# A change to a kernel

A Trainium2 kernel in Tile. Each change is traced through the code before it is run; then its result is given, and at the end why.

## The inputs

From the reference program:

~~~python
D_MODEL = 1024
BATCH = 1
SEQ = 512
DEPTH = 1
DEC_BATCH = 1
DEC_SEQ = 1024
PAST_LEN = 128
D_FF = 2816
MIX_WIDTH = D_MODEL
RG_WIDTH = D_MODEL // 4
RG_HEADS = 4
RG_BW = RG_WIDTH // RG_HEADS
RG_C = 8.0
CONV_W = 4
CONV_LEFT = 2
ATT_HEADS = 4
HEAD_DIM = D_MODEL // 16
ATT_WIDTH = ATT_HEADS * 2 * HEAD_DIM
F_WIDTH = MIX_WIDTH - RG_WIDTH - ATT_WIDTH
F_GROUPS = 4
F_GW = F_WIDTH // F_GROUPS
Q_BLOCK = 128
SPLITS = [RG_WIDTH, 2 * RG_WIDTH, 2 * RG_WIDTH + ATT_WIDTH, 2 * RG_WIDTH + 2 * ATT_WIDTH, 2 * RG_WIDTH + 3 * ATT_WIDTH]
V_OFF = 2 * RG_WIDTH + 2 * ATT_WIDTH
IN_WIDTH = 2 * RG_WIDTH + 3 * ATT_WIDTH + F_WIDTH
ALPHA = (2.0 * DEPTH) ** 0.25
BETA = (8.0 * DEPTH) ** -0.25
LN_EPS = 1e-5
NORM_EPS = 1e-5
kernel_name = 'hymba_rglru_diffattn_fnet_macaron_encoder'
~~~

The reference program's inputs, by name, type and shape:

~~~text
x_prompt: float32 [1, 512, 1024]
x_sample: float32 [1, 1024, 1024]
ln_g: float32 [1, 3, 1024]
ln_b: float32 [1, 3, 1024]
ffn1_wg: float32 [1, 1024, 2816]
ffn1_wu: float32 [1, 1024, 2816]
ffn1_wd: float32 [1, 2816, 1024]
ffn2_wg: float32 [1, 1024, 2816]
ffn2_wu: float32 [1, 1024, 2816]
ffn2_wd: float32 [1, 2816, 1024]
w_in: float32 [1, 1024, 2304]
conv_w: float32 [1, 4, 256]
conv_b: float32 [1, 256]
rg_wa: float32 [1, 2, 4, 64, 64]
rg_ba: float32 [1, 2, 256]
rg_wx: float32 [1, 2, 4, 64, 64]
rg_bx: float32 [1, 2, 256]
rg_lambda: float32 [1, 2, 256]
lambda_qk: float32 [1, 4, 64]
subln_g: float32 [1, 128]
w_out: float32 [1, 1024, 1024]
~~~

## The kernel

This version passes the check below.

~~~python
import math
from contextlib import ExitStack
import numpy as np
import concourse.bacc as bacc
import concourse.bass as bass
import concourse.tile as tile
from concourse import mybir
from concourse.bass_utils import run_bass_kernel_spmd
from concourse.masks import make_identity
dt = mybir.dt
F32, F32R, F16 = dt.float32, dt.float32r, dt.float16
AF = mybir.ActivationFunctionType
ALU = mybir.AluOpType
PSUM = bass.MemoryType.PSUM
DRAM = bass.MemoryType.DRAM
P = 128
D = 1024
KD = D // P
FF = 2816
CH = 512
SEQS = (512, 1024)
RG, HEADS, HD = 256, 4, 64
ATT = HEADS * 2 * HD
FW, FGW = 256, 64
ALPHA = 2.0 ** 0.25
EPS = 1e-5
LAM_INIT = 0.8 - 0.6 * math.exp(0.0)
OFF_Q, OFF_K, OFF_V, OFF_F = 2 * RG, 2 * RG + ATT, 2 * RG + 2 * ATT, 2 * RG + 3 * ATT
PASSES = ((0, 0), (0, 1), (1, 0))
DIST0 = 896
NCH, TPC = 3, CH // P
CHUNKS = ((0, 0), (1, 0), (1, CH))
SLOTS = {"xt": 3, "w": 5, "a": 14, "r": 2, "b": 3}
BANKS = {"mm": 4, "big": 2}
SQ_SCALE = 2.0 ** 64
def f32(ap):
    return ap.bitcast(F32)
class Kernel:
    def __init__(self, tc, ins, outs):
        self.tc, self.nc, self.ins, self.outs = tc, tc.nc, ins, outs
    def slot(self, tag, shape, dtype=F32):
        return self.pool.tile([P] + shape, dtype, tag=tag, name=tag, bufs=SLOTS[tag])
    def psum(self, tag, shape):
        return self.ps.tile([P] + shape, F32, tag=tag, name=tag, bufs=BANKS[tag])
    def tiny(self, tag, shape):
        return self.small.tile([P] + shape, F32, tag=tag, name=tag)
    def split(self, hi, lo, src):
        self.nc.scalar.copy(hi, src)
        self.nc.vector.tensor_sub(lo, src, f32(hi))
    def mm3(self, out, lhs, rhs, first, last):
        for n, (l, r) in enumerate(PASSES):
            self.nc.tensor.matmul(out, lhs(l), rhs(r), start=first and n == 0, stop=last and n == 2)
    def weights(self, src):
        _, a, b = src.shape
        raw = self.slot("r", [a, b])
        self.nc.sync.dma_start(raw, src)
        w = self.slot("w", [2, a, b], F32R)
        self.split(w[:, 0], w[:, 1], raw)
        return w
    def transposed(self, xt, col, x):
        ps = self.psum("big", [KD, P])
        for k in range(KD):
            self.nc.tensor.transpose(ps[:, k, :], x[:, k * P:(k + 1) * P], self.ident)
        self.split(xt[:, 0, :, col:col + P], xt[:, 1, :, col:col + P], ps)
    def load_rows(self, src, c):
        xs = []
        for t in range(TPC):
            x = self.slot("a", [D])
            self.nc.sync.dma_start(x, src[t * P:(t + 1) * P, :])
            xs.append(x)
        return xs
    def to_columns(self, rows):
        xt = self.slot("xt", [2, KD, CH], F32R)
        for t, x in enumerate(rows):
            self.transposed(xt, t * P, x)
        return xt
    def ln_params(self, i):
        p = self.slot("w", [2, D])
        for j, n in enumerate(("ln_g", "ln_b")):
            self.nc.sync.dma_start(p[:, j, :], self.ins[n][0][i:i + 1, :].to_broadcast([P, D]))
        return p
    def layer_norm(self, a, params, dst):
        nc = self.nc
        st = self.tiny("st", [2, 6])
        for i in range(2):
            nc.vector.bn_stats(st[:, i, :], a[:, i * CH:(i + 1) * CH])
        mv = self.tiny("mv", [2])
        nc.vector.bn_aggr(mv, st)
        rs = self.tiny("rs", [3])
        nc.vector.tensor_scalar_add(rs[:, 1:2], mv[:, 1:2], EPS / ALPHA ** 2)
        nc.gpsimd.tensor_tensor(rs[:, 0:1], rs[:, 1:2], self.mhalf[:, 0:1], op=ALU.pow)
        nc.vector.tensor_scalar(rs[:, 2:3], mv[:, 0:1], -1.0, rs[:, 0:1], op0=ALU.mult, op1=ALU.mult)
        nc.scalar.activation(a, a, AF.Identity, scale=rs[:, 0:1], bias=rs[:, 2:3])
        nc.vector.tensor_mul(a, a, params[:, 0, :])
        nc.gpsimd.tensor_add(a, a, params[:, 1, :])
        if dst is not None:
            nc.sync.dma_start(dst, a)
    def ffn(self, n, xts, accs, which, dsts, then):
        nc = self.nc
        wg, wu, wd = (self.ins[f"ffn{n}_{w}"][0] for w in ("wg", "wu", "wd"))
        def up(c, ws):
            pg, pu = self.psum("mm", [CH]), self.psum("mm", [CH])
            for pp, w in zip((pg, pu), ws):
                for k in range(KD):
                    self.mm3(pp, lambda l: w[:, l, k, :], lambda r: xts[c][:, r, k, :], k == 0, k == KD - 1)
            h = self.slot("b", [CH])
            nc.scalar.activation(h, pg, AF.Silu)
            nc.vector.tensor_mul(h, h, pu)
            ht = self.slot("a", [2, CH], F32R)
            self.split(ht[:, 0], ht[:, 1], h)
            return ht
        def down(c, ht, w):
            for t in range(TPC):
                pd = self.psum("big", [D])
                for dh in range(2):
                    sl = slice(dh * CH, (dh + 1) * CH)
                    self.mm3(pd[:, sl], lambda l: ht[:, l, t * P:(t + 1) * P], lambda r: w[:, r, 0, sl], True, True)
                nc.vector.scalar_tensor_tensor(accs[c][t], pd, 0.5 / ALPHA, accs[c][t], op0=ALU.mult, op1=ALU.add)
        C = len(dsts)
        for f0 in range(0, FF, P):
            ws = [self.weights(w[:, f0:f0 + P].rearrange("(k p) f -> p k f", p=P)) for w in (wg, wu)]
            w = self.weights(wd[f0:f0 + P, None, :])
            if f0 < FF - P:
                pending = None
                for c in range(C):
                    if callable(xts[c]):
                        xts[c] = xts[c]()
                    ht = up(c, ws)
                    if pending:
                        down(*pending, w)
                    pending = c, ht
                down(*pending, w)
            else:
                params = self.ln_params(which)
                for c in range(C):
                    down(c, up(c, ws), w)
                    for t in range(TPC):
                        self.layer_norm(accs[c][t], params, dsts[c][t * P:(t + 1) * P, :])
                    then(c)
    def project(self, xts):
        nc = self.nc
        w_in = self.ins["w_in"][0]
        def block(off):
            w = self.weights(w_in[:, off:off + P].rearrange("(k p) f -> p k f", p=P))
            for c in range(NCH):
                ps = self.psum("mm", [CH])
                for k in range(KD):
                    self.mm3(ps, lambda l: w[:, l, k, :], lambda r: xts[c][:, r, k, :], k == 0, k == KD - 1)
                q, c0 = CHUNKS[c]
                yield q, slice(c0, c0 + CH), ps
        def plain(name, off):
            for j in range(2):
                for q, sl, ps in block(off + j * P):
                    e = self.slot("b", [CH])
                    nc.scalar.copy(e, ps)
                    nc.sync.dma_start(self.scr[name, q][j, :, sl], e)
        plain("rx", 0)
        plain("rg", RG)
        for h in range(HEADS):
            sc = HD ** -0.5 * 2.0 ** (2 * (h + 1))
            for j, off in enumerate((OFF_Q, OFF_K)):
                for q, sl, ps in block(off + h * P):
                    e = [self.slot("b", [CH], F32R) for _ in range(2)]
                    if j == 0:
                        nc.scalar.mul(e[0], ps, sc)
                        nc.vector.scalar_tensor_tensor(e[1], ps, sc, f32(e[0]), op0=ALU.mult, op1=ALU.subtract)
                    else:
                        self.split(e[0], e[1], ps)
                    for l in range(2):
                        nc.sync.dma_start(f32(self.scr["qk", q, h, j])[l, :, sl], f32(e[l]))
        for j in range(2):
            off = OFF_V + j * 2 * P
            ws = [self.weights(w_in[i * CH:(i + 1) * CH, off:off + 2 * P].rearrange("(k p) f -> p k f", p=P)) for i in range(2)]
            for c in range(NCH):
                q, c0 = CHUNKS[c]
                for t in range(TPC):
                    ps = self.psum("mm", [CH])[:, :2 * P]
                    for k in range(KD):
                        self.mm3(ps, lambda l: xts[c][:, l, k, t * P:(t + 1) * P], lambda r: ws[k // 4][:, r, k % 4, :],
                                 k == 0, k == KD - 1)
                    e = self.slot("b", [2, 2 * P], F32R)
                    self.split(e[:, 0], e[:, 1], ps)
                    nc.sync.dma_start(f32(self.scr["v", q])[c0 // P + t, :, :, j * 2 * P:(j + 1) * 2 * P], f32(e))
        plain("f", OFF_F)
    def rglru_consts(self):
        nc, ins, c = self.nc, self.ins, self.consts
        self.cw = c.tile([P, 4, 2], F32, name="cw")
        self.cb = c.tile([P, 2], F32, name="cb")
        self.ba = c.tile([P, 2, 2, 2], F32, name="ba")
        v = c.tile([P, 6, 4], F32, name="softplus")
        lam = v[:, 5].rearrange("p (a b) -> p a b", a=2)
        for cb in range(2):
            s = slice(cb * P, (cb + 1) * P)
            nc.sync.dma_start(self.cw[:, :, cb], ins["conv_w"][0][:, s].rearrange("j p -> p j"))
            nc.sync.dma_start(self.cb[:, cb:cb + 1], ins["conv_b"][0][s, None])
            for g, n in enumerate(("rg_ba", "rg_bx")):
                nc.sync.dma_start(self.ba[:, :, g, cb], ins[n][0][:, s].rearrange("d p -> p d"))
            nc.sync.dma_start(lam[:, :, cb], ins["rg_lambda"][0][:, s].rearrange("d p -> p d"))
        l4, z, e, s2, poly = v[:, 5], v[:, 0], v[:, 1], v[:, 2], v[:, 3]
        nc.vector.tensor_scalar(z, l4, -1.0, None, op0=ALU.mult)
        nc.vector.tensor_tensor(e, z, l4, op=ALU.min)
        nc.scalar.activation(e, e, AF.Exp)
        nc.vector.tensor_scalar_add(s2, e, 2.0)
        nc.vector.reciprocal(s2, s2)
        nc.vector.tensor_mul(e, e, s2)
        nc.vector.tensor_mul(s2, e, e)
        nc.vector.memset(poly, 1.0 / 17)
        for k in range(15, 0, -2):
            nc.vector.tensor_mul(poly, poly, s2)
            nc.vector.tensor_scalar_add(poly, poly, 1.0 / k)
        nc.vector.tensor_mul(poly, poly, e)
        nc.vector.tensor_scalar(z, z, 0.0, None, op0=ALU.max)
        nc.vector.scalar_tensor_tensor(z, poly, 2.0, z, op0=ALU.mult, op1=ALU.add)
        self.cl = c.tile([P, 2, 2, 2], F32, name="cl")
        for j in range(2):
            nc.vector.tensor_scalar(self.cl[:, j].rearrange("p a b -> p (a b)"), z, (-8.0, 8.0)[j], None, op0=ALU.mult)
    def rglru_gates(self):
        nc = self.nc
        gw = [self.slot("a", [2, 2, 2, P], F32R) for _ in range(2)]
        raw = self.slot("r", [2, 2, 2, P])
        nc.vector.memset(raw, 0.0)
        for g, n in enumerate(("rg_wa", "rg_wx")):
            for hf in range(2):
                for d in range(2):
                    s = slice(hf * HD, (hf + 1) * HD)
                    nc.sync.dma_start(raw[s, d, g, :, s], self.ins[n][0][d, hf::2].rearrange("c i j -> i c j"))
        self.split(gw[0], gw[1], raw)
        return gw
    def rglru(self, q, S, gw):
        nc = self.nc
        nch = S // CH
        for cb in range(2):
            rx = self.slot("a", [S])
            nc.sync.dma_start(rx, self.scr["rx", q][cb])
            xc = self.slot("a", [S])
            nc.vector.tensor_scalar(xc, rx, self.cw[:, 2, cb:cb + 1], self.cb[:, cb:cb + 1], op0=ALU.mult, op1=ALU.add)
            for j, o in ((0, -2), (1, -1), (3, 1)):
                d, s = slice(max(0, -o), S - max(0, o)), slice(max(0, o), S + min(0, o))
                nc.vector.scalar_tensor_tensor(xc[:, d], rx[:, s], self.cw[:, j, cb:cb + 1], xc[:, d], op0=ALU.mult, op1=ALU.add)
            xs = []
            for c in range(nch):
                x = self.slot("a", [2, CH], F32R)
                self.split(x[:, 0], x[:, 1], xc[:, c * CH:(c + 1) * CH])
                xs.append(x)
            hs = []
            for d in range(2):
                gates = []
                for g in range(2):
                    o = self.slot("a", [S])
                    for c in range(nch):
                        ps = self.psum("mm", [CH])
                        self.mm3(ps, lambda l: gw[l][:, d, g, cb, :], lambda r: xs[c][:, r], True, True)
                        nc.scalar.activation(o[:, c * CH:(c + 1) * CH], ps, AF.Sigmoid, bias=self.ba[:, d, g, cb:cb + 1])
                    gates.append(o)
                r, i = gates
                a, m = self.slot("a", [S]), self.slot("a", [S])
                nc.scalar.activation(a, r, AF.Exp, scale=self.cl[:, 0, d, cb:cb + 1])
                nc.scalar.activation(r, r, AF.Tanh, scale=self.cl[:, 1, d, cb:cb + 1])
                nc.vector.tensor_mul(m, a, a)
                nc.vector.scalar_tensor_tensor(m, m, 1.0, r, op0=ALU.add, op1=ALU.mult)
                nc.scalar.activation(m, m, AF.Sqrt, scale=SQ_SCALE)
                nc.vector.scalar_tensor_tensor(i, i, SQ_SCALE ** -0.5, xc, op0=ALU.mult, op1=ALU.mult)
                nc.vector.tensor_mul(i, i, m)
                if d == 0:
                    nc.vector.tensor_tensor_scan(m, a, i, 0.0, op0=ALU.mult, op1=ALU.add)
                else:
                    nc.vector.tensor_tensor_scan(m[:, ::-1], a[:, ::-1], i[:, ::-1], 0.0, op0=ALU.mult, op1=ALU.add)
                hs.append(m)
            nc.vector.tensor_add(hs[0], hs[0], hs[1])
            g = self.slot("a", [S])
            nc.sync.dma_start(g, self.scr["rg", q][cb])
            nc.scalar.activation(g, g, AF.Gelu_apprx_tanh)
            nc.vector.tensor_mul(g, g, hs[0])
            for c in range(nch):
                sl = slice(c * CH, (c + 1) * CH)
                y = self.slot("a", [2, CH], F32R)
                self.split(y[:, 0], y[:, 1], g[:, sl])
                nc.sync.dma_start(f32(self.scr["y", q, cb])[:, :, sl].rearrange("a p s -> p a s"), f32(y))
    def attention_consts(self):
        nc, c = self.nc, self.consts
        lq = self.slot("b", [4, HD])
        nc.sync.dma_start(lq.rearrange("p a b -> p (a b)"),
                          self.ins["lambda_qk"][0].rearrange("a b -> (a b)")[None, :].to_broadcast([P, 4 * HD]))
        nc.vector.tensor_mul(lq[:, 0::2, :], lq[:, 0::2, :], lq[:, 1::2, :])
        self.lam = c.tile([P, 4], F32, name="lam")
        sm, self.nlam, self.subg = self.lam[:, 0:2], self.lam[:, 2:3], self.lam[:, 3:4]
        nc.vector.tensor_reduce(sm, lq[:, 0::2, :], axis=mybir.AxisListType.X, op=ALU.add)
        nc.scalar.activation(sm, sm, AF.Exp)
        nc.vector.tensor_sub(self.nlam, sm[:, 1:2], sm[:, 0:1])
        nc.vector.tensor_scalar_add(self.nlam, self.nlam, -LAM_INIT)
        nc.sync.dma_start(self.subg, self.ins["subln_g"][0][:, None])
        nc.vector.tensor_scalar(self.subg, self.subg, 1.0 - LAM_INIT, None, op0=ALU.mult)
    def distances(self):
        nc = self.nc
        t, d = (self.slot("a", [DIST0 + SEQS[1]], F16) for _ in range(2))
        nc.gpsimd.iota(t, pattern=[[-1, DIST0 + SEQS[1]]], base=DIST0, channel_multiplier=1, allow_small_or_imprecise_dtypes=True)
        nc.vector.scalar_tensor_tensor(d, t, -1.0, t, op0=ALU.mult, op1=ALU.min)
        return d
    def attention(self, q, S, h, dist):
        nc = self.nc
        NB, JQ = S // P, CH // P
        slope = 2.0 ** (-2 * (h + 1))
        pack = self.slot("xt", [8, S], F32R)
        qs, kd, vv = pack[:, 0:2], pack[:, 2:6].rearrange("p (a c) s -> p a c s", a=2), pack[:, 6:8].rearrange("p a (b e) -> p a b e", e=P)
        for i in range(2):
            s = slice(i * HD, (i + 1) * HD)
            nc.sync.dma_start(f32(qs[s]), f32(self.scr["qk", q, h, 0])[i].rearrange("(c p) s -> p c s", p=HD))
            for hl in range(2):
                nc.sync.dma_start(f32(kd[s, hl]), f32(self.scr["qk", q, h, 1])[hl].rearrange("(c p) s -> p c s", p=HD))
        for hl in range(2):
            nc.sync.dma_start(f32(vv[:, hl]), f32(self.scr["v", q])[:, :, hl, h * P:(h + 1) * P].rearrange("t p e -> p t e"))
        for qc in range(S // CH):
            wt = self.slot("xt", [2, NB, CH], F32R)
            zz = self.tiny("zz", [JQ, 2])
            for j in range(JQ):
                qb = qc * JQ + j
                sb = [self.slot("a", [S]) for _ in range(2)]
                mx = self.tiny("mx", [6])
                for c in range(2):
                    ps = self.psum("big", [S])
                    for kc in range(S // CH):
                        sl = slice(kc * CH, (kc + 1) * CH)
                        for hl in range(2):
                            nc.tensor.matmul(ps[:, sl], qs[:, c, qb * P:(qb + 1) * P], kd[:, hl, c, sl],
                                             start=hl == 0, stop=hl == 1)
                    x0 = DIST0 - P * qb
                    nc.vector.tensor_tensor_reduce(sb[c], ps, dist[:, x0:x0 + S], op0=ALU.add, op1=ALU.max,
                                                   scale=1.0, scalar=-3.0e38, accum_out=mx[:, c:c + 1])
                    nc.vector.tensor_scalar(mx[:, 2 + c:3 + c], mx[:, c:c + 1], -slope, None, op0=ALU.mult)
                    nc.scalar.activation(sb[c], sb[c], AF.Exp, scale=slope, bias=mx[:, 2 + c:3 + c],
                                         accum_out=zz[:, j, c:c + 1])
                nc.vector.reciprocal(mx[:, 4:5], zz[:, j, 1:2])
                nc.vector.tensor_scalar(mx[:, 5:6], mx[:, 4:5], zz[:, j, 0:1], self.nlam, op0=ALU.mult, op1=ALU.mult)
                nc.vector.scalar_tensor_tensor(sb[0], sb[1], mx[:, 5:6], sb[0], op0=ALU.mult, op1=ALU.add)
                ps = self.psum("big", [NB, P])
                for kb in range(NB):
                    nc.tensor.transpose(ps[:, kb, :], sb[0][:, kb * P:(kb + 1) * P], self.ident)
                sl = slice(j * P, (j + 1) * P)
                self.split(wt[:, 0, :, sl], wt[:, 1, :, sl], ps)
            po = self.psum("mm", [CH])
            for kb in range(NB):
                self.mm3(po, lambda l: vv[:, l, kb, :], lambda r: wt[:, r, kb, :], kb == 0, kb == NB - 1)
            o = self.slot("b", [CH])
            nc.scalar.copy(o, po)
            sq = self.slot("r", [CH])
            nc.gpsimd.tensor_mul(sq, o, o)
            pn = self.psum("mm", [CH])
            for j in range(JQ):
                nc.tensor.matmul(pn[:, j:j + 1], sq[:, j * P:(j + 1) * P], self.ones, start=True, stop=True)
            ms = self.tiny("ms", [2, JQ])
            nc.vector.scalar_tensor_tensor(ms[:, 0], zz[:, :, 0], EPS, zz[:, :, 0], op0=ALU.mult, op1=ALU.mult)
            nc.vector.scalar_tensor_tensor(ms[:, 0], pn[:, 0:JQ], 1.0 / P, ms[:, 0], op0=ALU.mult, op1=ALU.add)
            nc.gpsimd.tensor_tensor(ms[:, 1], ms[:, 0], self.mhalf[:, 0:JQ], op=ALU.pow)
            pb = self.psum("mm", [CH])
            for j in range(JQ):
                nc.tensor.transpose(pb[:, j * P:(j + 1) * P], ms[:, 1, j:j + 1].to_broadcast([P, P]), self.ident)
            nc.vector.scalar_tensor_tensor(o, o, self.subg, pb, op0=ALU.mult, op1=ALU.mult)
            y = [self.slot("b", [CH], F32R) for _ in range(2)]
            self.split(y[0], y[1], o)
            for l in range(2):
                nc.sync.dma_start(f32(self.scr["y", q, 2 + h])[l, :, qc * CH:(qc + 1) * CH], f32(y[l]))
    def fnet(self, q, S):
        nc = self.nc
        H = S // 2
        NS = H // P
        ct = self.slot("r", [2, 2 * P], F32R)
        nc.gpsimd.dma_start(ct, self.ins["chan"][q].rearrange("a p n -> p a n"))
        abs_ = []
        for cb in range(2):
            f, fp = self.slot("a", [S]), self.slot("a", [2, H])
            nc.sync.dma_start(f, self.scr["f", q][cb])
            nc.vector.tensor_add(fp[:, 0], f[:, :H], f[:, H:])
            nc.vector.tensor_sub(fp[:, 1], f[:, :H], f[:, H:])
            fs = self.slot("w", [2, 2, H], F32R)
            self.split(fs[:, 0], fs[:, 1], fp)
            ab = [self.slot("w", [NS, 2, 2 * P], F32R) for _ in range(2)]
            for s in range(NS):
                ps = self.psum("mm", [2, 2 * P])
                for m in range(2):
                    self.mm3(ps[:, m, :], lambda l: fs[:, l, m, s * P:(s + 1) * P], lambda r: ct[:, r, :], True, True)
                self.split(ab[0][:, s], ab[1][:, s], ps)
            abs_.append(ab)
        ys = [[self.slot("a", [S], F32R) for _ in range(2)] for _ in range(2)]
        tab = self.ins[f"dft{q}"]
        for m in range(2):
            pss = [self.psum("mm", [CH]) for _ in range(2)]
            for cs in range(2):
                for s in range(NS):
                    t = [self.slot("b", [H], F32R) for _ in range(2)]
                    for l in range(2):
                        nc.gpsimd.dma_start(t[l], tab[m, cs, l, s * P:(s + 1) * P, :])
                    for cb in range(2):
                        self.mm3(pss[cb][:, :H], lambda l: abs_[cb][l][:, s, m, cs * P:(cs + 1) * P], lambda r: t[r],
                                 cs == 0 and s == 0, cs == 1 and s == NS - 1)
            for cb in range(2):
                self.split(ys[cb][0][:, m::2], ys[cb][1][:, m::2], pss[cb][:, :H])
        for cb in range(2):
            for l in range(2):
                nc.sync.dma_start(f32(self.scr["y", q, 6 + cb])[l], f32(ys[cb][l]))
    def out_proj(self, c, src, dst, params):
        nc = self.nc
        w_out = self.ins["w_out"][0]
        q, c0 = CHUNKS[c]
        yt = self.slot("xt", [2, KD, CH], F32R)
        for e in range(KD):
            nc.sync.dma_start(f32(yt[:, :, e, :]), f32(self.scr["y", q, e])[:, :, c0:c0 + CH].rearrange("a p s -> p a s"))
        accs = self.load_rows(src, c)
        for dq in range(4):
            sl = slice(dq * 2 * P, (dq + 1) * 2 * P)
            ws = [self.weights(w_out[i * CH:(i + 1) * CH, sl].rearrange("(k p) f -> p k f", p=P)) for i in range(2)]
            for t in range(TPC):
                ps = self.psum("mm", [CH])[:, :2 * P]
                for e in range(KD):
                    self.mm3(ps, lambda l: yt[:, l, e, t * P:(t + 1) * P], lambda r: ws[e // 4][:, r, e % 4, :], e == 0, e == KD - 1)
                nc.vector.scalar_tensor_tensor(accs[t][:, sl], ps, 1.0 / ALPHA, accs[t][:, sl], op0=ALU.mult, op1=ALU.add)
                if dq == 3:
                    self.layer_norm(accs[t], params, None)
        return accs
    def run(self):
        tc, nc, ins = self.tc, self.nc, self.ins
        with ExitStack() as ctx:
            self.consts = c = ctx.enter_context(tc.tile_pool(name="consts", bufs=1))
            self.small = ctx.enter_context(tc.tile_pool(name="small", bufs=4))
            dram = ctx.enter_context(tc.tile_pool(name="dram", bufs=1, space=DRAM))
            self.ps = ctx.enter_context(tc.tile_pool(name="ps", bufs=1, space=PSUM))
            self.pool = ctx.enter_context(tc.tile_pool(name="slots", bufs=1))
            self.ident = c.tile([P, P], F32, name="ident")
            make_identity(nc, self.ident)
            self.mhalf = c.tile([P, 4], F32, name="mhalf")
            nc.vector.memset(self.mhalf, -0.5)
            self.ones = c.tile([P, 1], F32, name="ones")
            nc.vector.memset(self.ones, 1.0)
            self.scr = {}
            for q, S in enumerate(SEQS):
                for n in ("rx", "rg", "f"):
                    self.scr[n, q] = dram.tile([2, P, S], F32, name=f"{n}_{q}")
                for h in range(HEADS):
                    for j in range(2):
                        self.scr["qk", q, h, j] = dram.tile([2, P, S], F32R, name=f"qk{q}{h}{j}")
                self.scr["v", q] = dram.tile([S // P, P, 2, ATT], F32R, name=f"v_{q}")
                for e in range(KD):
                    self.scr["y", q, e] = dram.tile([2, P, S], F32R, name=f"y{q}{e}")
            x1 = [dram.tile([CH, D], F32, name=f"x1_{i}") for i in range(NCH)]
            xs = [(ins["x_prompt"], ins["x_sample"])[q][0][c0:c0 + CH, :] for q, c0 in CHUNKS]
            outs = [self.outs[q][0][c0:c0 + CH, :] for q, c0 in CHUNKS]
            self.rglru_consts()
            accs = [self.load_rows(x, i) for i, x in enumerate(xs)]
            xts = [lambda r=r: self.to_columns(r) for r in accs]
            nxt = {}
            def then(i):
                nxt[i] = self.to_columns(accs[i])
            self.ffn(1, xts, accs, 0, x1, then)
            self.project([nxt[i] for i in range(NCH)])
            gw = self.rglru_gates()
            for q, S in enumerate(SEQS):
                self.rglru(q, S, gw)
            self.attention_consts()
            dist = self.distances()
            for h in range(HEADS):
                self.attention(0, SEQS[0], h, dist)
            for q, S in enumerate(SEQS):
                self.fnet(q, S)
            accs = []
            for h in range(HEADS):
                self.attention(1, SEQS[1], h, dist)
                if h == 1:
                    params = self.ln_params(1)
                    accs.append(self.out_proj(0, x1[0], None, params))
            for i in range(1, NCH):
                accs.append(self.out_proj(i, x1[i], None, params))
            xts = [lambda r=r: self.to_columns(r) for r in accs]
            self.ffn(2, xts, accs, 2, outs, lambda i: None)
def _r12(x):
    b = np.asarray(x, np.float32).view(np.uint32).astype(np.uint64)
    b = (b + 0x7FF + ((b >> 12) & 1)) & 0xFFFFF000
    return b.astype(np.uint32).view(np.float32)
def _hi_lo(x):
    hi = _r12(x.astype(np.float32))
    return np.stack([hi, _r12(x - hi)])
def _tables():
    out = {}
    chan = []
    for q, S in enumerate(SEQS):
        s = np.arange(S // 2)[:, None]
        t = []
        for m in range(2):
            ang = 2 * np.pi * ((s * (2 * np.arange(S // 2)[None, :] + m)) % S) / S
            t.append(np.stack([_hi_lo(np.cos(ang)), _hi_lo(-np.sin(ang))]))
        out[f"dft{q}"] = np.ascontiguousarray(np.stack(t).astype(np.float32))
        c = np.arange(FGW)
        ang = 2 * np.pi * ((c[:, None] * c[None, :]) % FGW) / FGW
        m = np.zeros((P, 2, 2, FGW))
        for g in range(2):
            for i, w in enumerate((np.cos(ang), np.sin(ang))):
                m[g * FGW:(g + 1) * FGW, i, g, :] = w / math.sqrt(S * FGW)
        chan.append(_hi_lo(m.reshape(P, 2 * P)))
    out["chan"] = np.ascontiguousarray(np.stack(chan).astype(np.float32))
    return out
def kernel(**inputs):
    nc = bacc.Bacc("TRN2", target_bir_lowering=False, num_devices=1)
    arrays, ins = {}, {}
    for name, a in {**inputs, **_tables()}.items():
        a = np.ascontiguousarray(a)
        arrays[f"in_{name}"] = a
        ins[name] = nc.dram_tensor(f"in_{name}", a.shape, dt.from_np(a.dtype), kind="ExternalInput").ap()
    outs = [nc.dram_tensor(f"out_{i}", (1, S, D), F32, kind="ExternalOutput").ap() for i, S in enumerate(SEQS)]
    with tile.TileContext(nc) as tc:
        Kernel(tc, ins, outs).run()
    r = run_bass_kernel_spmd(nc, [arrays], core_ids=[0])
    return tuple(r.results[0][f"out_{i}"] for i in range(2))
~~~

## The check

Each version is built for the chip and then run in the instruction-level simulator with its race detector on. The run must end, and the outputs must be finite and agree with the reference within bounds. A version can fail by a data race, a semaphore race, a deadlock, NaN or inf, wrong values, a read of memory that it has not written, or a refusal by the build. The simulator fills memory that was never written with NaN and refuses most reads of bytes that still belong to an earlier tile. Tile gives a tile its slot at its first write; tiles of one tag take their slots in the order in which the code first writes them, while other ready work may be reordered; a deadlock over slots is found when the kernel is built. The race detector takes semaphore waits and drains, with what follows from them, as order. Queue order serves between TensorE's matmuls and transposes, except in the row-tile case below; on another engine it does not order a compute instruction's write after an earlier compute instruction's read, whatever the distance. It also counts as data races, when nothing orders them, two engines on one PSUM bank and 32-partition quadrant, reads included; two matmuls from different row tiles of one tiling mode into one bank and quadrant; and two Pool instructions in which different Q7 cores both read or both write the same 16 partitions, the cores being counted from each operand's start partition. A wait on an engine's compute instruction covers its earlier compute instructions. Most reads of SBUF or PSUM bytes last written under another tensor's name are refused, padding included.

## Change 1, to the kernel above

~~~diff
--- before.py
+++ after.py
@@ -1,5 +1,6 @@
 import math
 from contextlib import ExitStack
+from itertools import chain
 import numpy as np
 import concourse.bacc as bacc
 import concourse.bass as bass
@@ -31,10 +32,19 @@
 NCH, TPC = 3, CH // P
 CHUNKS = ((0, 0), (1, 0), (1, CH))
 SLOTS = {"xt": 3, "w": 5, "a": 14, "r": 2, "b": 3}
-BANKS = {"mm": 4, "big": 2}
+BANKS = {"big": 3, "mm": 2}
 SQ_SCALE = 2.0 ** 64
 def f32(ap):
     return ap.bitcast(F32)
+def run(steps):
+    for _ in steps:
+        pass
+def along(steps, others, after, each):
+    for n, _ in enumerate(steps):
+        if n >= after:
+            for _ in range(each):
+                next(others, None)
+    run(others)
 class Kernel:
     def __init__(self, tc, ins, outs):
         self.tc, self.nc, self.ins, self.outs = tc, tc.nc, ins, outs
@@ -99,13 +109,13 @@
         nc = self.nc
         wg, wu, wd = (self.ins[f"ffn{n}_{w}"][0] for w in ("wg", "wu", "wd"))
         def up(c, ws):
-            pg, pu = self.psum("mm", [CH]), self.psum("mm", [CH])
-            for pp, w in zip((pg, pu), ws):
+            ps = self.psum("big", [2, CH])
+            for i, w in enumerate(ws):
                 for k in range(KD):
-                    self.mm3(pp, lambda l: w[:, l, k, :], lambda r: xts[c][:, r, k, :], k == 0, k == KD - 1)
+                    self.mm3(ps[:, i, :], lambda l: w[:, l, k, :], lambda r: xts[c][:, r, k, :], k == 0, k == KD - 1)
             h = self.slot("b", [CH])
-            nc.scalar.activation(h, pg, AF.Silu)
-            nc.vector.tensor_mul(h, h, pu)
+            nc.scalar.activation(h, ps[:, 0, :], AF.Silu)
+            nc.vector.tensor_mul(h, h, ps[:, 1, :])
             ht = self.slot("a", [2, CH], F32R)
             self.split(ht[:, 0], ht[:, 1], h)
             return ht
@@ -143,7 +153,7 @@
         def block(off):
             w = self.weights(w_in[:, off:off + P].rearrange("(k p) f -> p k f", p=P))
             for c in range(NCH):
-                ps = self.psum("mm", [CH])
+                ps = self.psum("big", [CH])
                 for k in range(KD):
                     self.mm3(ps, lambda l: w[:, l, k, :], lambda r: xts[c][:, r, k, :], k == 0, k == KD - 1)
                 q, c0 = CHUNKS[c]
@@ -154,8 +164,9 @@
                     e = self.slot("b", [CH])
                     nc.scalar.copy(e, ps)
                     nc.sync.dma_start(self.scr[name, q][j, :, sl], e)
-        plain("rx", 0)
-        plain("rg", RG)
+                    yield
+        yield from plain("rx", 0)
+        yield from plain("rg", RG)
         for h in range(HEADS):
             sc = HD ** -0.5 * 2.0 ** (2 * (h + 1))
             for j, off in enumerate((OFF_Q, OFF_K)):
@@ -168,20 +179,22 @@
                         self.split(e[0], e[1], ps)
                     for l in range(2):
                         nc.sync.dma_start(f32(self.scr["qk", q, h, j])[l, :, sl], f32(e[l]))
+                    yield
         for j in range(2):
             off = OFF_V + j * 2 * P
             ws = [self.weights(w_in[i * CH:(i + 1) * CH, off:off + 2 * P].rearrange("(k p) f -> p k f", p=P)) for i in range(2)]
             for c in range(NCH):
                 q, c0 = CHUNKS[c]
                 for t in range(TPC):
-                    ps = self.psum("mm", [CH])[:, :2 * P]
+                    ps = self.psum("big", [2 * P])
                     for k in range(KD):
                         self.mm3(ps, lambda l: xts[c][:, l, k, t * P:(t + 1) * P], lambda r: ws[k // 4][:, r, k % 4, :],
                                  k == 0, k == KD - 1)
                     e = self.slot("b", [2, 2 * P], F32R)
                     self.split(e[:, 0], e[:, 1], ps)
                     nc.sync.dma_start(f32(self.scr["v", q])[c0 // P + t, :, :, j * 2 * P:(j + 1) * 2 * P], f32(e))
-        plain("f", OFF_F)
+                yield
+        yield from plain("f", OFF_F)
     def rglru_consts(self):
         nc, ins, c = self.nc, self.ins, self.consts
         self.cw = c.tile([P, 4, 2], F32, name="cw")
@@ -242,6 +255,7 @@
                 x = self.slot("a", [2, CH], F32R)
                 self.split(x[:, 0], x[:, 1], xc[:, c * CH:(c + 1) * CH])
                 xs.append(x)
+            yield
             hs = []
             for d in range(2):
                 gates = []
@@ -252,6 +266,7 @@
                         self.mm3(ps, lambda l: gw[l][:, d, g, cb, :], lambda r: xs[c][:, r], True, True)
                         nc.scalar.activation(o[:, c * CH:(c + 1) * CH], ps, AF.Sigmoid, bias=self.ba[:, d, g, cb:cb + 1])
                     gates.append(o)
+                    yield
                 r, i = gates
                 a, m = self.slot("a", [S]), self.slot("a", [S])
                 nc.scalar.activation(a, r, AF.Exp, scale=self.cl[:, 0, d, cb:cb + 1])
@@ -266,6 +281,7 @@
                 else:
                     nc.vector.tensor_tensor_scan(m[:, ::-1], a[:, ::-1], i[:, ::-1], 0.0, op0=ALU.mult, op1=ALU.add)
                 hs.append(m)
+                yield
             nc.vector.tensor_add(hs[0], hs[0], hs[1])
             g = self.slot("a", [S])
             nc.sync.dma_start(g, self.scr["rg", q][cb])
@@ -276,6 +292,7 @@
                 y = self.slot("a", [2, CH], F32R)
                 self.split(y[:, 0], y[:, 1], g[:, sl])
                 nc.sync.dma_start(f32(self.scr["y", q, cb])[:, :, sl].rearrange("a p s -> p a s"), f32(y))
+            yield
     def attention_consts(self):
         nc, c = self.nc, self.consts
         lq = self.slot("b", [4, HD])
@@ -296,47 +313,69 @@
         nc.gpsimd.iota(t, pattern=[[-1, DIST0 + SEQS[1]]], base=DIST0, channel_multiplier=1, allow_small_or_imprecise_dtypes=True)
         nc.vector.scalar_tensor_tensor(d, t, -1.0, t, op0=ALU.mult, op1=ALU.min)
         return d
-    def attention(self, q, S, h, dist):
-        nc = self.nc
-        NB, JQ = S // P, CH // P
-        slope = 2.0 ** (-2 * (h + 1))
-        pack = self.slot("xt", [8, S], F32R)
-        qs, kd, vv = pack[:, 0:2], pack[:, 2:6].rearrange("p (a c) s -> p a c s", a=2), pack[:, 6:8].rearrange("p a (b e) -> p a b e", e=P)
-        for i in range(2):
-            s = slice(i * HD, (i + 1) * HD)
-            nc.sync.dma_start(f32(qs[s]), f32(self.scr["qk", q, h, 0])[i].rearrange("(c p) s -> p c s", p=HD))
+    def attention(self, blocks, dist):
+        nc = self.nc
+        JQ = CH // P
+        def load(q, h):
+            S = SEQS[q]
+            pack = self.slot("xt", [8, S], F32R)
+            qs, kd = pack[:, 0:2], pack[:, 2:6].rearrange("p (a c) s -> p a c s", a=2)
+            vv = pack[:, 6:8].rearrange("p a (b e) -> p a b e", e=P)
+            for i in range(2):
+                s = slice(i * HD, (i + 1) * HD)
+                nc.sync.dma_start(f32(qs[s]), f32(self.scr["qk", q, h, 0])[i].rearrange("(c p) s -> p c s", p=HD))
+                for hl in range(2):
+                    nc.sync.dma_start(f32(kd[s, hl]), f32(self.scr["qk", q, h, 1])[hl].rearrange("(c p) s -> p c s", p=HD))
             for hl in range(2):
-                nc.sync.dma_start(f32(kd[s, hl]), f32(self.scr["qk", q, h, 1])[hl].rearrange("(c p) s -> p c s", p=HD))
-        for hl in range(2):
-            nc.sync.dma_start(f32(vv[:, hl]), f32(self.scr["v", q])[:, :, hl, h * P:(h + 1) * P].rearrange("t p e -> p t e"))
-        for qc in range(S // CH):
-            wt = self.slot("xt", [2, NB, CH], F32R)
-            zz = self.tiny("zz", [JQ, 2])
-            for j in range(JQ):
-                qb = qc * JQ + j
-                sb = [self.slot("a", [S]) for _ in range(2)]
-                mx = self.tiny("mx", [6])
-                for c in range(2):
-                    ps = self.psum("big", [S])
-                    for kc in range(S // CH):
-                        sl = slice(kc * CH, (kc + 1) * CH)
-                        for hl in range(2):
-                            nc.tensor.matmul(ps[:, sl], qs[:, c, qb * P:(qb + 1) * P], kd[:, hl, c, sl],
-                                             start=hl == 0, stop=hl == 1)
-                    x0 = DIST0 - P * qb
-                    nc.vector.tensor_tensor_reduce(sb[c], ps, dist[:, x0:x0 + S], op0=ALU.add, op1=ALU.max,
-                                                   scale=1.0, scalar=-3.0e38, accum_out=mx[:, c:c + 1])
-                    nc.vector.tensor_scalar(mx[:, 2 + c:3 + c], mx[:, c:c + 1], -slope, None, op0=ALU.mult)
-                    nc.scalar.activation(sb[c], sb[c], AF.Exp, scale=slope, bias=mx[:, 2 + c:3 + c],
-                                         accum_out=zz[:, j, c:c + 1])
-                nc.vector.reciprocal(mx[:, 4:5], zz[:, j, 1:2])
-                nc.vector.tensor_scalar(mx[:, 5:6], mx[:, 4:5], zz[:, j, 0:1], self.nlam, op0=ALU.mult, op1=ALU.mult)
-                nc.vector.scalar_tensor_tensor(sb[0], sb[1], mx[:, 5:6], sb[0], op0=ALU.mult, op1=ALU.add)
-                ps = self.psum("big", [NB, P])
-                for kb in range(NB):
-                    nc.tensor.transpose(ps[:, kb, :], sb[0][:, kb * P:(kb + 1) * P], self.ident)
-                sl = slice(j * P, (j + 1) * P)
-                self.split(wt[:, 0, :, sl], wt[:, 1, :, sl], ps)
+                nc.sync.dma_start(f32(vv[:, hl]), f32(self.scr["v", q])[:, :, hl, h * P:(h + 1) * P].rearrange("t p e -> p t e"))
+            return qs, kd, vv
+        packs, chunks = {}, {}
+        def scores(q, h, qb):
+            S = SEQS[q]
+            slope = 2.0 ** (-2 * (h + 1))
+            if qb == 0:
+                packs[q, h] = load(q, h)
+            qs, kd, _ = packs[q, h]
+            j = qb % JQ
+            if j == 0:
+                zz = self.tiny("zz", [JQ, 2])
+                chunks[q, h, qb // JQ] = [zz, None]
+            zz = chunks[q, h, qb // JQ][0]
+            sb = [self.slot("a", [S]) for _ in range(2)]
+            mx = self.tiny("mx", [6])
+            for c in range(2):
+                ps = self.psum("big", [S])
+                for kc in range(S // CH):
+                    sl = slice(kc * CH, (kc + 1) * CH)
+                    for hl in range(2):
+                        nc.tensor.matmul(ps[:, sl], qs[:, c, qb * P:(qb + 1) * P], kd[:, hl, c, sl],
+                                         start=hl == 0, stop=hl == 1)
+                x0 = DIST0 - P * qb
+                nc.vector.tensor_tensor_reduce(sb[c], ps, dist[:, x0:x0 + S], op0=ALU.add, op1=ALU.max,
+                                               scale=1.0, scalar=-3.0e38, accum_out=mx[:, c:c + 1])
+                nc.vector.tensor_scalar(mx[:, 2 + c:3 + c], mx[:, c:c + 1], -slope, None, op0=ALU.mult)
+                nc.scalar.activation(sb[c], sb[c], AF.Exp, scale=slope, bias=mx[:, 2 + c:3 + c],
+                                     accum_out=zz[:, j, c:c + 1])
+            return sb, mx
+        def weigh(q, h, qb, sb, mx):
+            NB, j = SEQS[q] // P, qb % JQ
+            chunk = chunks[q, h, qb // JQ]
+            zz = chunk[0]
+            if j == 0:
+                chunk[1] = self.slot("xt", [2, NB, CH], F32R)
+            wt = chunk[1]
+            nc.vector.reciprocal(mx[:, 4:5], zz[:, j, 1:2])
+            nc.vector.tensor_scalar(mx[:, 5:6], mx[:, 4:5], zz[:, j, 0:1], self.nlam, op0=ALU.mult, op1=ALU.mult)
+            nc.vector.scalar_tensor_tensor(sb[0], sb[1], mx[:, 5:6], sb[0], op0=ALU.mult, op1=ALU.add)
+            ps = self.psum("big", [NB, P])
+            for kb in range(NB):
+                nc.tensor.transpose(ps[:, kb, :], sb[0][:, kb * P:(kb + 1) * P], self.ident)
+            sl = slice(j * P, (j + 1) * P)
+            self.split(wt[:, 0, :, sl], wt[:, 1, :, sl], ps)
+        def values(q, h, qc):
+            NB = SEQS[q] // P
+            zz, wt = chunks.pop((q, h, qc))
+            vv = packs[q, h][2]
             po = self.psum("mm", [CH])
             for kb in range(NB):
                 self.mm3(po, lambda l: vv[:, l, kb, :], lambda r: wt[:, r, kb, :], kb == 0, kb == NB - 1)
@@ -359,6 +398,20 @@
             self.split(y[0], y[1], o)
             for l in range(2):
                 nc.sync.dma_start(f32(self.scr["y", q, 2 + h])[l, :, qc * CH:(qc + 1) * CH], f32(y[l]))
+        ahead, whole = scores(*blocks[0]), None
+        for n, block in enumerate(blocks):
+            now = ahead
+            if n + 1 < len(blocks):
+                ahead = scores(*blocks[n + 1])
+            if whole:
+                values(*whole)
+                whole = None
+            weigh(*block, *now)
+            q, h, qb = block
+            if qb % JQ == JQ - 1:
+                whole = q, h, qb // JQ
+            yield
+        values(*whole)
     def fnet(self, q, S):
         nc = self.nc
         H = S // 2
@@ -379,6 +432,7 @@
                 for m in range(2):
                     self.mm3(ps[:, m, :], lambda l: fs[:, l, m, s * P:(s + 1) * P], lambda r: ct[:, r, :], True, True)
                 self.split(ab[0][:, s], ab[1][:, s], ps)
+                yield
             abs_.append(ab)
         ys = [[self.slot("a", [S], F32R) for _ in range(2)] for _ in range(2)]
         tab = self.ins[f"dft{q}"]
@@ -386,36 +440,36 @@
             pss = [self.psum("mm", [CH]) for _ in range(2)]
             for cs in range(2):
                 for s in range(NS):
-                    t = [self.slot("b", [H], F32R) for _ in range(2)]
-                    for l in range(2):
-                        nc.gpsimd.dma_start(t[l], tab[m, cs, l, s * P:(s + 1) * P, :])
+                    t = self.slot("a", [2, H], F32R)
+                    nc.gpsimd.dma_start(t, tab[m, cs, :, s * P:(s + 1) * P, :].rearrange("a p n -> p a n"))
                     for cb in range(2):
-                        self.mm3(pss[cb][:, :H], lambda l: abs_[cb][l][:, s, m, cs * P:(cs + 1) * P], lambda r: t[r],
+                        self.mm3(pss[cb][:, :H], lambda l: abs_[cb][l][:, s, m, cs * P:(cs + 1) * P], lambda r: t[:, r],
                                  cs == 0 and s == 0, cs == 1 and s == NS - 1)
             for cb in range(2):
                 self.split(ys[cb][0][:, m::2], ys[cb][1][:, m::2], pss[cb][:, :H])
+            yield
         for cb in range(2):
             for l in range(2):
                 nc.sync.dma_start(f32(self.scr["y", q, 6 + cb])[l], f32(ys[cb][l]))
-    def out_proj(self, c, src, dst, params):
+    def out_proj(self, c, src, params, accs):
         nc = self.nc
         w_out = self.ins["w_out"][0]
         q, c0 = CHUNKS[c]
         yt = self.slot("xt", [2, KD, CH], F32R)
         for e in range(KD):
             nc.sync.dma_start(f32(yt[:, :, e, :]), f32(self.scr["y", q, e])[:, :, c0:c0 + CH].rearrange("a p s -> p a s"))
-        accs = self.load_rows(src, c)
+        accs += self.load_rows(src, c)
         for dq in range(4):
             sl = slice(dq * 2 * P, (dq + 1) * 2 * P)
             ws = [self.weights(w_out[i * CH:(i + 1) * CH, sl].rearrange("(k p) f -> p k f", p=P)) for i in range(2)]
             for t in range(TPC):
-                ps = self.psum("mm", [CH])[:, :2 * P]
+                ps = self.psum("mm", [2 * P])
                 for e in range(KD):
                     self.mm3(ps, lambda l: yt[:, l, e, t * P:(t + 1) * P], lambda r: ws[e // 4][:, r, e % 4, :], e == 0, e == KD - 1)
                 nc.vector.scalar_tensor_tensor(accs[t][:, sl], ps, 1.0 / ALPHA, accs[t][:, sl], op0=ALU.mult, op1=ALU.add)
                 if dq == 3:
                     self.layer_norm(accs[t], params, None)
-        return accs
+                yield
     def run(self):
         tc, nc, ins = self.tc, self.nc, self.ins
         with ExitStack() as ctx:
@@ -450,24 +504,22 @@
             def then(i):
                 nxt[i] = self.to_columns(accs[i])
             self.ffn(1, xts, accs, 0, x1, then)
-            self.project([nxt[i] for i in range(NCH)])
             gw = self.rglru_gates()
-            for q, S in enumerate(SEQS):
-                self.rglru(q, S, gw)
+            recurrent = chain(*(self.rglru(q, S, gw) for q, S in enumerate(SEQS)))
+            along(self.project([nxt[i] for i in range(NCH)]), recurrent, 12, 1)
             self.attention_consts()
             dist = self.distances()
-            for h in range(HEADS):
-                self.attention(0, SEQS[0], h, dist)
-            for q, S in enumerate(SEQS):
-                self.fnet(q, S)
-            accs = []
-            for h in range(HEADS):
-                self.attention(1, SEQS[1], h, dist)
-                if h == 1:
-                    params = self.ln_params(1)
-                    accs.append(self.out_proj(0, x1[0], None, params))
+            blocks = [[(q, h, b) for h in range(HEADS) for b in range(S // P)] for q, S in enumerate(SEQS)]
+            accs = [[] for _ in range(NCH)]
+            def prompt_out():
+                yield from self.fnet(1, SEQS[1])
+                params.append(self.ln_params(1))
+                yield from self.out_proj(0, x1[0], params[0], accs[0])
+            params = []
+            along(self.attention(blocks[0], dist), self.fnet(0, SEQS[0]), 2, 1)
+            along(self.attention(blocks[1], dist), prompt_out(), 2, 2)
             for i in range(1, NCH):
-                accs.append(self.out_proj(i, x1[i], None, params))
+                run(self.out_proj(i, x1[i], params[0], accs[i]))
             xts = [lambda r=r: self.to_columns(r) for r in accs]
             self.ffn(2, xts, accs, 2, outs, lambda i: None)
 def _r12(x):
~~~

### Trace

1. The hunks in order.
 - Imports `chain`; `BANKS` becomes big 3, mm 2; helpers `run` and `along` are added.
 - `up` takes one "big" tile `[2, CH]` instead of two "mm" tiles.
 - `project` becomes a generator whose PSUM is "big".
 - `rglru` gets yields.
 - `attention` takes a block list: `scores` runs one block ahead (tags "xt", "a", "big"), `weigh` writes `wt` ("xt", "big"), and `values` ("mm", "b", "r") is held back one iteration.
 - `fnet` gets yields, and `t` becomes one "a" tile `[2, H]`.
 - `out_proj` is a generator that fills `accs` and takes "mm" `[2 * P]`.
 - `run` interleaves project with rglru, and attention with fnet and the first `out_proj`.

2. PSUM space. A "big" tile is at most 1024 fp32, 4 KiB, two banks; an "mm" tile is one. 3*2 + 2*1 = 8 banks, exactly what there is. In `up`, `ps[:, 0, :]` and `ps[:, 1, :]` are 2 KiB each, so each accumulation group has its own bank. The Trainium skill's PSUM page makes the clearing of written-bits per bank and quadrant, so the second `start` leaves the first group's bits alone. Silu reads one bank and the multiply the other. Closed.

3. SBUF. The new `t` in "a" is 2*512*4 = 4096 bytes, the size of `sb` at S=1024, so no tag grows. It is filled by one gpsimd DMA into an F32R tile. That is a cast, which the Trainium skill's DMA page allows from GpSimd only. Closed.

4. Does rglru read `scr["rx"]` or `scr["rg"]` too early? `plain("rx")` yields 2*3 = 6 times and `plain("rg")` another 6, n = 0 to 11. `along(..., 12, 1)` first advances rglru at n = 12, after all twelve DMAs have been written in the code. Project then gives 24 + 6 + 6 = 36 steps; rglru needs 32 yields. In S=1024 its peak in "a" is about gw 2, xc 1, xs 2, hs 1 and four more, 10 of 14; project takes none. rglru uses "mm", project "big". Closed by those counts.

5. Attention over `blocks[0]`, tag "xt", 3 slots. Head 0 holds pack0 and wt0. In iteration 3 `scores(0,1,0)` loads pack1, making three. Iteration 4 runs `values(0,0,0)`, whose last reads free pack0 and wt0, and only then does `weigh` first write wt1. The interleaved fnet takes no "xt". Its 6 yields plus the tail fit in the 14 calls made at n = 2 to 15. Holds.

6. "w", "r", "a" and "mm" in fnet. At cb = 1, `fs` plus four `ab` tiles make 5 of 5 "w", with no other user interleaved. `ct` holds one "r" and `sq` takes the other. "a" holds dist 1, sb 4, ys 4 and `t`, at most 14. `pss` takes both "mm" slots, and both are released by the splits before the yield, so `po` of a later `values` follows freely. Closed.

7. Attention over `blocks[1]` with `prompt_out`, `along(..., 2, 2)`. fnet(1): H = 512, NS = 4, so 2*4 yields in the channel phase and 2 in the m loop, 10 in all. Calls 1 and 2 come after iteration n = 2, calls 3 and 4 after n = 3, and so on, with 9 and 10 after n = 6. Call 11, after n = 7, finishes fnet, loads params and enters `out_proj(0, ...)`. That first writes `yt = self.slot("xt", [2, KD, CH], F32R)`, then issues the matmuls into `self.psum("mm", [2 * P])`. Call 12 does t = 1.

8. Which "xt" tiles live at that point? S = 1024, 8 blocks per head, two chunks. Iteration 0: pack0 (head 0) and wtA. Iteration 4: `values(1,0,0)` frees wtA, then `weigh` writes wtB. Iteration 7: `ahead = scores(*blocks[8])` with blocks[8] = (1,1,0), qb 0, so pack1 is loaded; then `weigh(1,0,7)` completes wtB and sets `whole = (1,0,1)`. The yield follows. `values(1,0,1)`, which reads `vv` of pack0 and wtB, runs only in iteration 8. So pack0, wtB and pack1 fill all three slots, and `yt` is a fourth.

9. Can `yt` simply wait until `values(1,0,1)` frees a slot? In code order, after yt:
 - call 11: out_proj's `ps` in "mm", whose first matmul reads `yt[:, l, e, ...]`;
 - call 12: a second such `ps`;
 - iteration 8: `scores` in "big", then `values` with `po = self.psum("mm", [CH])`.
 First writes within a tag keep code order, so `po` cannot be written before the two out_proj tiles of "mm", and those cannot be written before `yt` is filled. `yt` needs pack0 or wtB released, and both are read by the matmuls into `po`. pack1 is no way out: it is read by blocks 8 to 15 and by their `values`, which come later still. The ring is yt → slot of pack0/wtB → `po` → out_proj `ps` → yt.

10. Could reordering break the ring? Scores of block 8 may run ahead, being in "big" and "a", but release no "xt" slot. A second free "mm" slot does not help, since the order of first writes, not the slot count, holds `po` back. Weights of out_proj can load, but their matmuls still need `yt`. The old code ran whole attention calls before `out_proj`, so its packs were fully read by then; this ring is new.

11. Remaining places. From n = 8 to 14 the other fourteen out_proj steps (calls 13 to 26) would finish before pack2 at iteration 15, so only the entry of `yt` collides. The later `out_proj(1)` and `out_proj(2)` run after attention's final `values`. `params` is filled before its use at `params[0]`. Those are clean.

12. Weighing. Bank space, DRAM order and the other tags close. The entry of `yt` at n = 7 forms a cycle over "xt" slots and "mm" order that no reordering opens, on every schedule. The forecast is a slot deadlock found at the build.

Verdict before the run: it deadlocks (chance of passing: 8 in 100).

### Result

The version deadlocked.

~~~text
DeadlockException: Deadlock detected!
Tile xt_10397 (needed by I-10398, InstDMACopy from kernel.py::460) is waiting for a slot of tag 'xt' (without tag= or offset=, a tile's tag is its name) of pool 'slots' (bufs=3); all of that tag's slots are held by xt_10076, xt_10347, xt_9796.
Tile big_10796 (needed by I-10797, InstMatmult from kernel.py::351) is waiting for a slot of tag 'big' (without tag= or offset=, a tile's tag is its name) of pool 'ps' (bufs=3); all of that tag's slots are held by big_10549, big_10634, big_10729.
If the tiles on a line above must be live at the same time, raise bufs= for their tag or give some of them another tag.
  line 559, in kernel: with tile.TileContext(nc) as tc:
~~~

## Trying a fix

Steps 8 and 9 found this fault. By code order `xt_9796`, `xt_10076` and `xt_10347` are pack0, wtB and pack1, and `xt_10397` is `yt`. The "big" line is likely its consequence. The repair must enter `yt` where an "xt" slot can come free, as after iteration 8, and finish it before iteration 15.

~~~diff
--- before.py
+++ after.py
@@ -518,5 +518,5 @@
             params = []
             along(self.attention(blocks[0], dist), self.fnet(0, SEQS[0]), 2, 1)
-            along(self.attention(blocks[1], dist), prompt_out(), 2, 2)
+            along(self.attention(blocks[1], dist), prompt_out(), 5, 3)
             for i in range(1, NCH):
                 run(self.out_proj(i, x1[i], params[0], accs[i]))
~~~

Calls 10 to 12 now follow iteration 8, so call 11 writes `yt` beside pack1 and wtC. Call 26, the last use of `yt`, follows iteration 13, before pack2. At iteration 12 wtD takes wtC's slot, so "xt" stays at 3. "a" stays within 14: dist, four sb and four rows, or `ys` with `t`. "w" peaks at 5 in fnet, and "mm" tiles end before each yield. What remains is a different fault that the deadlock hid. Chance of passing: 85 in 100.

The patched version passed the check.

The pass confirms that the ring at the entry of `yt` is gone and that no hidden fault stops this version. The patch cures the fault, for the check; nothing was run on a chip. It gives up the `fnet(1, ...)` overlap after iterations 2 to 4, packing the same steps more densely. "The repair must ... finish it before iteration 15" is stricter than the code: steps of `out_proj` taken after iteration 15 wait for nothing of pack2, so they could still release `yt`. Steps taken after iteration 16 could not. Their "mm" tiles queue behind the `po` of `values(1,1,1)`, which needs `weigh(1,1,7)`, whose "big" tile queues behind those of `scores(1,2,0)`, which read pack2. No run tested either finish. `out_proj` could also follow attention.

## Why change 1 failed

The rule, from the message and the check's terms, is this. A tile takes a slot at its first write, and tiles of one tag are first written in code order. If every holder of a tag waits for work queued behind the waiting tile, the build stops.

Before the change, `out_proj` was entered only after a whole `attention` call. Its last `po` was then ahead of every "mm" tile of `out_proj`, so the pack and `wt` could be released.

On a chip. The build stops while the instructions are being ordered, so no program exists and nothing reaches a chip.

The trace in hindsight. The forecast was right and by the real cause: steps 7 to 9 decided it. The message confirms the "xt" wait.

Step 10 is false in "Scores of block 8 may run ahead": those scores are written in iteration 7, before `yt`; the ones that can run ahead of it start at block 9. Its conclusion, that they release no "xt" slot, stands.

These counts hold: 36 and 32 steps in step 4, 6 yields against 14 calls in step 5, fourteen remaining `out_proj` steps in step 11. The deadlock settles the doubt in step 10 about reordering. The trace did not foresee the "big" wait, likely a consequence of the same ring: the splits of blocks 8, 9 and 10 need a `wt` that queues behind `yt`. The patched version passed with only the call schedule changed, which agrees with step 11 that only the entry of `yt` collides.

To carry over. When a generator is interleaved with a software pipeline that holds back its last consumer, count the slots of each shared tag at the exact call where the generator first writes one. Where all are held, check that the work releasing at least one of them is not queued behind the waiting tile, whether by the data it reads or by the first-write order of any tag.
